# A change to a kernel

A Trainium2 kernel in raw Bass. Each change is traced through the code before it is run; then its result is given, and at the end why.

## The inputs

From the reference program:

~~~python
D_MODEL = 1024
BATCH = 1
SEQ = 1024
DEPTH = 1
D_MIX = D_MODEL
ATTN_HEADS = 8
HEAD_DIM = 64
D_ATTN = ATTN_HEADS * HEAD_DIM
D_CONV = D_MIX - D_ATTN
CONV_GROUPS = 8
CONV_K = 31
DILATED_PATTERNS = ((128, 1), (512, 4), (2048, 16))
BLK = 128
D_FF = 2816
D_IN = 3 * D_ATTN + 2 * D_CONV
EPS = 1e-6
kernel_name = "hybrid_dilated_attn_conformer_conv_macaron"
_drawn_inputs = setup_inputs
def setup_inputs(seed: int = 0) -> dict:
    key = jax.random.key(seed)
    ks = jax.random.split(key, 20)
    L = DEPTH
    def nrm(k, shape, scale):
        return jax.random.normal(k, shape, jnp.float32) * scale
    def gain(k, shape):
        return 1.0 + 0.02 * jax.random.normal(k, shape, jnp.float32)
    return {
        "x": jax.random.normal(ks[0], (BATCH, SEQ, D_MODEL), jnp.float32),
        "ffn1_norm": gain(ks[1], (L, D_MODEL)),
        "ffn1_w_gate": nrm(ks[2], (L, D_MODEL, D_FF), D_MODEL ** -0.5),
        "ffn1_w_up": nrm(ks[3], (L, D_MODEL, D_FF), D_MODEL ** -0.5),
        "ffn1_w_down": nrm(ks[4], (L, D_FF, D_MODEL), D_FF ** -0.5),
        "mix_norm": gain(ks[5], (L, D_MODEL)),
        "w_in": nrm(ks[6], (L, D_MODEL, D_IN), D_MODEL ** -0.5),
        "q_norm": gain(ks[7], (L, HEAD_DIM)),
        "k_norm": gain(ks[8], (L, HEAD_DIM)),
        "conv_w": nrm(ks[9], (L, CONV_K, D_CONV), CONV_K ** -0.5),
        "conv_b": nrm(ks[10], (L, D_CONV), 0.02),
        "conv_ln_g": gain(ks[11], (L, D_CONV)),
        "conv_ln_b": nrm(ks[12], (L, D_CONV), 0.02),
        "w_out": nrm(ks[13], (L, D_MIX, D_MODEL), D_MIX ** -0.5),
        "ffn2_norm": gain(ks[14], (L, D_MODEL)),
        "ffn2_w_gate": nrm(ks[15], (L, D_MODEL, D_FF), D_MODEL ** -0.5),
        "ffn2_w_up": nrm(ks[16], (L, D_MODEL, D_FF), D_MODEL ** -0.5),
        "ffn2_w_down": nrm(ks[17], (L, D_FF, D_MODEL), D_FF ** -0.5),
    }
def setup_inputs(seed=0):
    import zlib
    import numpy as np
    out = dict(_drawn_inputs(seed))
    spreads = {}
    factors = {'ffn1_norm': 6.081,
     'mix_norm': 5.854,
     'q_norm': 8.0,
     'k_norm': 8.0,
     'conv_b': 29.312,
     'conv_ln_g': 47.432,
     'conv_ln_b': 56.912,
     'ffn2_norm': 7.826}
    for name, (base, spread) in spreads.items():
        noise = np.random.default_rng([zlib.crc32(name.encode()), seed]).standard_normal(out[name].shape)
        drawn = base * np.exp(spread * noise) if base else spread * noise
        out[name] = __import__('jax').numpy.asarray(drawn.astype(out[name].dtype))
    for name, factor in factors.items():
        out[name] = (out[name] * factor).astype(out[name].dtype)
    return out
~~~

## The kernel

This version passes the check below. Parts that the changes do not touch are left out, as marked.

~~~python
import concourse.bass as bass
from concourse import mybir
from contextlib import ExitStack
F32 = mybir.dt.float32
F32R = mybir.dt.float32r
ALU = mybir.AluOpType
ACT = mybir.ActivationFunctionType
ds = bass.ds
P = 128
D = 1024
SEQ = 1024
DT = D // P
HALF = 512
FF = 2816
FT = FF // P
CHUNKS = FT // 2
HEADS, DH = 8, 64
PAIRS = HEADS // 2
TAPS = 31
CHAIN = TAPS + 1
EPS = 1e-6
NEG = -1e30
SLOTS = 6
UNIT = 1024
U_FFN1 = 0
# ... lines 26 to 38 stand in the diff
C_LG = C_CB + 4
C_LB = C_LG + 4
C_QG = C_LB + 4
C_KG = C_QG + 1
C_N = C_KG + 1
def build(nc, xT, stream, smalls, cols_in, ident_in, table_in, outT):
    h_spill = nc.dram_tensor("h_spill", (P, DT * SEQ), F32).ap()
    ctx = ExitStack()
    with ctx:
        def sb(name, shape, dt):
            return ctx.enter_context(nc.sbuf_tensor(name, shape, dt))
        def sem(name):
            return ctx.enter_context(nc.semaphore(name))
        xh = sb("xh", [P, 8, SEQ], F32R)
        xl = sb("xl", [P, 8, SEQ], F32R)
        h = sb("h", [P, 8, SEQ], F32)
        wraw = sb("wraw", [P, 2, UNIT], F32)
        wh = sb("wh", [P, SLOTS, UNIT], F32R)
        wl = sb("wl", [P, SLOTS, UNIT], F32R)
        ah = sb("ah", [P, 2, SEQ], F32R)
        al = sb("al", [P, 2, SEQ], F32R)
        y = sb("y", [P, 4, SEQ], F32)
        glu = sb("glu", [P, TAPS - 1 + SEQ], F32)
        tmp = sb("tmp", [P, 4, HALF], F32)
# ... lines 63 to 69 stand in the diff
        negmax = sb("negmax", [P, 32], F32)
        rowsum = sb("rowsum", [P, 32], F32)
        rowinv = sb("rowinv", [P, 32], F32)
        ps = ctx.enter_context(nc.psum_tensor("ps", [P, 8, 512], F32))
        def flat(buf, first, n):
            return buf[:, first:, :].rearrange("p a n -> p (a n)")[:, 0:n]
        def th(t):
            return slice(t * HALF, (t + 1) * HALF)
        scores = [wraw[:, 0, :], wraw[:, 1, :], flat(tmp, 0, 1024), flat(rt, 0, 1024)]
        table = flat(rt, 2, 1024)
        v_hi = [flat(ah, 0, 2048), flat(al, 0, 2048)]
        v_lo = [flat(wh, 4, 2048), flat(wl, 4, 2048)]
        V_HI = [wh[:, 0, :], wh[:, 2, :]]
        V_LO = [wh[:, 1, :], wh[:, 3, :]]
        def probs(n):
            b, k = n // 16, (n // 2) % 2
# ... lines 86 to 91 stand in the diff
        w_hi = [sem(f"w_hi{s}") for s in range(SLOTS)]
        w_lo = [sem(f"w_lo{s}") for s in range(SLOTS)]
        done = [[sem(f"done{s}_{t}") for t in range(2)] for s in range(4)]
        down_last = sem("down_last")
        gbank = [sem(f"gbank{t}") for t in range(2)]
        ubank = [sem(f"ubank{t}") for t in range(2)]
        a_hi = [sem(f"a_hi{t}") for t in range(2)]
        a_lo = [sem(f"a_lo{t}") for t in range(2)]
        down = sem("down")
        dbank = sem("dbank")
        norms = {}
        for ph in ("ffn1", "proj", "ffn2"):
            norms[ph] = {k: sem(f"{ph}_{k}") for k in ("sq", "acc", "stat", "root", "inv", "spread", "scale", "xn", "hi", "lo0", "lo1")}
# ... lines 105 to 130 left out
        pn_rdy = sem("pn_rdy")
        t_rdy = sem("t_rdy")
# ... lines 133 to 136 left out
        o_rdy = sem("o_rdy")
        mix_hi = sem("mix_hi")
        mix_lo = sem("mix_lo")
        h_back = sem("h_back")
        wobank = sem("wobank")
# ... lines 142 to 147 stand in the diff
        CREDIT = 17
        def unit(n):
            g, r = (n % 16) // 4, n % 4
            return n // 16, 7 - g if r % 2 == 0 else g, 1 - r // 2
        def raw_scores(n):
            return flat(ps, 2 * (n % 2), (unit(n)[1] + 1) * P)
        def turned(n):
            return flat(ps, 3 + 2 * (n % 2), (unit(n)[1] + 1) * P).rearrange("p (j q) -> p j q", q=P)
        def block_of(m):
            return 4 * (m // 2) + 2 + m % 2
        @block.sync
        def _(sp):
# ... lines 160 to 172 stand in the diff
                sp.wait_ge(w_lo[s - 2], 1)
                load_unit(s, s % 2)
            def ffn_loads(ph, first):
                f0, f45 = FILL[ph], FILL45[ph]
                with sp.Fori(0, CHUNKS) as i:
                    for s in (4, 5):
                        sp.wait_ge(w_lo[s - 2], i + (f0 + 1))
                        load_unit(i * 6 + (first + s), s % 2)
                    for s in range(4):
                        if s < 2:
                            sp.wait_ge(w_lo[s + 4], i + (f45 + 1))
                        else:
                            sp.wait_ge(w_lo[s - 2], i + (f0 + 2))
                        load_unit(i * 6 + (first + 6 + s), s % 2)
            def four_loads(ph, steps, first):
                f0 = FILL[ph]
                with sp.Fori(0, steps) as i:
                    for s in range(4):
                        sp.wait_ge(w_lo[(s + 2) % 4], i + (f0 + (1 if s < 2 else 2)))
                        load_unit(i * 4 + (first + 4 + s), s % 2)
# ... lines 193 to 198 left out
            sp.dma_start(table, table_in).then_inc(tab_in, 16)
            sp.wait_ge(v_l, 8)
            with sp.Fori(0, 2) as it:
                for b in range(2):
                    sp.wait_ge(pv_rdy, it * NU + (16 * b + 1))
                    for dst, src in ((V_HI[b], v_hi), (V_LO[b], v_lo)):
                        for q in range(2):
                            sp.dma_start(
                                dst.bitcast(F32).rearrange("p (t c) -> p t c", c=P)[:, 4 * q:4 * q + 4, :],
                                src[q].bitcast(F32).rearrange("p (t c) -> p t c", c=HALF)[:, :, ds(it * (2 * P) + b * P, P)],
                            ).then_inc(vs_in[b], 16)
                    sp.wait_ge(st_lo, it * 4 + (2 * b + 2))
                    k0 = 4 * b
                    qh, ql, kh = xl[:, k0, :], xl[:, k0 + 1, :], xl[:, k0 + 2, :]
                    lo, hi = slice(0, DH), slice(DH, P)
                    for dst, src in (
                        (xh[hi, k0 + 1, :], qh[hi, :]), (xh[lo, k0 + 1, :], ql[hi, :]),
                        (xh[lo, k0 + 3, :], kh[hi, :]), (xh[hi, k0 + 3, :], kh[hi, :]),
                        (xh[lo, k0, :], qh[lo, :]), (xh[hi, k0, :], ql[lo, :]),
                        (xh[lo, k0 + 2, :], kh[lo, :]), (xh[hi, k0 + 2, :], kh[lo, :]),
                    ):
                        sp.dma_start(dst.bitcast(F32), src.bitcast(F32)).then_inc(st_in[b], 16)
# ... lines 221 to 227 stand in the diff
                sp.wait_ge(dbank, 4 + DUSE["ffn2"] + 16 * (CHUNKS - 1) + q + 1)
                sp.dma_start(outT[:, d, th(t)], h[:, d, th(t)]).then_inc(stored, 16)
            sp.wait_ge(stored, 256)
# ... lines 231 to 249 stand in the diff
                    pool.tensor_tensor(wl[:, s, :], wraw[:, s % 2, :], wh[:, s, :].bitcast(F32), ALU.subtract).then_inc(w_lo[s], 1)
            pool.wait_ge(qk_n, 4 * PAIRS)
            pool.wait_ge(done[3][1], FILL["v"] + 1)
            with pool.Fori(0, 2) as it:
                for b in range(2):
                    pool.wait_ge(pv_rdy, it * NU + (16 * b + 1))
                    q_k = [h[:, ds(it * 4 + (2 * b + which), 1), :].rearrange("p a n -> p (a n)") for which in range(2)]
                    for which in range(2):
                        pool.tensor_copy(xl[:, 4 * b + 2 * which, :], q_k[which]).then_inc(st_hi, 1)
                    pool.wait_ge(st_hi, it * 4 + (2 * b + 2))
                    pool.sem_inc(carried, 1)
# ... lines 261 to 301 stand in the diff
                with act.Fori(0, CHUNKS) as i:
# ... lines 303 to 309 stand in the diff
                                for s in (4, 5):
                                    act.wait_ge(down_last, i + (f45 + 1))
                                    act.wait_ge(raw_in[s % 2], i * 48 + 16 * ((u0 + s) // 2 + 1))
                                    nc.scalar.activation(wh[:, s, :], wraw[:, s % 2, :], ACT.Copy).then_inc(w_hi[s], 1)
                            act.wait_ge(ubank[t], i * 2 + (b0 + f + 2))
                            nc.scalar.activation(ah[:, f, th(t)], tmp[:, 2 + t, :], ACT.Copy).then_inc(a_hi[t], 1)
                            if t == 1:
                                for s in (2 * f, 2 * f + 1):
                                    act.wait_ge(done[s][1], i + (f0 + 1))
                                    act.wait_ge(raw_in[s % 2], i * 48 + 16 * ((u0 + 6 + s) // 2 + 1))
                                    nc.scalar.activation(wh[:, s, :], wraw[:, s % 2, :], ACT.Copy).then_inc(w_hi[s], 1)
# ... lines 321 to 335 stand in the diff
                for t in range(2):
                    act.wait_ge(done[0][t], i + (f0 + 1))
                    act.wait_ge(ubank[t], i * 2 + (b0 + 1))
                    nc.scalar.activation(tmp[:, t, :], ps[:, 2 * t, :], ACT.Sigmoid).then_inc(gbank[t], 1)
                for s in (0, 1):
                    act.wait_ge(done[s][1], i + (f0 + 1))
                    act.wait_ge(raw_in[s % 2], i * 32 + 16 * ((U_PROJ + 4 + s) // 2 + 1))
                    nc.scalar.activation(wh[:, s, :], wraw[:, s % 2, :], ACT.Copy).then_inc(w_hi[s], 1)
                for t in range(2):
                    constants_there(act)
                    act.wait_ge(done[2][t], i + (f0 + 1))
                    nc.scalar.activation(h[:, ds(i * 2, 1), th(t)].rearrange("p a n -> p (a n)"), ps[:, 2 * t, :], ACT.Copy).then_inc(gbank[t], 1)
                    constants_there(act)
                    act.wait_ge(done[3][t], i + (f0 + 1))
                    nc.scalar.activation(h[:, ds(i * 2 + 1, 1), th(t)].rearrange("p a n -> p (a n)"), ps[:, 2 * t + 1, :], ACT.Copy).then_inc(ubank[t], 1)
                for s in (2, 3):
                    act.wait_ge(done[s][1], i + (f0 + 1))
                    act.wait_ge(raw_in[s % 2], i * 32 + 16 * ((U_PROJ + 4 + s) // 2 + 1))
                    nc.scalar.activation(wh[:, s, :], wraw[:, s % 2, :], ACT.Copy).then_inc(w_hi[s], 1)
            def v_out(tt):
                if tt in (3, 7):
                    act.wait_ge(done[3][tt // 4], FILL["v"] + 1)
# ... lines 358 to 408 left out
            with act.Fori(0, 2) as it:
# ... lines 410 to 421 left out
                for n in range(NU + LAG + 2):
                    if LAG <= n < NU + LAG:
                        probs_hi(n - LAG)
                    if n < NU:
# ... lines 426 to 428 left out
                        nc.scalar.activation(scores[n % 4][:, 0:nk], scores[n % 4][:, 0:nk], ACT.Exp, bias=negmax[:, n:n + 1],
                                             scale=-1.0, accum_out=rowsum[:, n:n + 1]).then_inc(p_rdy, 1)
# ... lines 431 to 433 left out
            act.wait_ge(ptl_rdy, 2 * NU)
            act.wait_ge(pv_rdy, 2 * NU + CREDIT)
            for s in range(2):
                act.dma_start(wraw[:, s, :], stream[U_WO + s, :, :]).then_inc(raw_in[s], 16)
            def wo_unit(s):
                act.wait_ge(raw_in[s % 2], 16 * ((U_WO + s) // 2 + 1))
                nc.scalar.activation(wh[:, s, :], wraw[:, s % 2, :], ACT.Copy).then_inc(w_hi[s], 1)
            def mix(m):
                act.wait_ge(o_rdy, 64)
                src = h[:, 2 * m, :] if m < 4 else y[:, m - 4, :]
                nc.scalar.activation(xh[:, m, :], src, ACT.Copy).then_inc(mix_hi, 1)
            for m in range(DT):
                if m == 2:
                    wo_unit(0)
                    wo_unit(1)
                mix(m)
            for s in (2, 3):
# ... lines 451 to 494 stand in the diff
                                                ALU.subtract).then_inc(a_lo[t], 1)
                    def add_down(q):
                        t, d = q // 8, q % 8
                        if q == 15:
                            dve.wait_ge(down_last, i + (f45 + 2))
                        else:
                            dve.wait_ge(down, i * 15 + (15 * d0 // 16 + q + 1))
                        nc.vector.scalar_tensor_tensor(out=h[:, d, th(t)], in0=ps[:, 4 + q % 4, :], scalar=0.5,
                                                       in1=h[:, d, th(t)], op0=ALU.mult, op1=ALU.add).then_inc(dbank, 1)
                    b_ffn = {"ffn1": 0, "ffn2": 2 * CHUNKS}[ph]
                    gated(0, 0)
                    lo_part(4, i + (f45 + 1))
                    lo_part(5, i + (f45 + 1))
                    gated(0, 1)
                    lo_part(0, i + (f0 + 2))
                    lo_part(1, i + (f0 + 2))
                    gated(1, 0)
                    gated(1, 1)
                    for q in range(16):
                        add_down(q)
                        if q == 3:
                            lo_part(2, i + (f0 + 2))
                            lo_part(3, i + (f0 + 2))
# ... lines 518 to 530 stand in the diff
            with dve.Fori(0, PAIRS) as i:
                dve.wait_ge(tapc, i * CHAIN + 1)
                for t in range(2):
                    dve.wait_ge(gbank[t], i * 2 + (b0 + 2))
                    dve.wait_ge(done[1][t], i + (f0 + 1))
                    nc.vector.tensor_tensor(glu[:, TAPS - 1 + t * HALF:TAPS - 1 + (t + 1) * HALF], tmp[:, t, :], ps[:, 2 * t + 1, :],
                                            ALU.mult).then_inc(ubank[t], 1)
                ytile = y[:, ds(i, 1), :].rearrange("p a n -> p (a n)")
                odd = flat(rt, 0, SEQ)
                for k in range(TAPS):
                    if k == 0:
                        dve.wait_ge(ubank[1], i * 2 + (b0 + 2))
                        nc.vector.tensor_scalar(ytile, glu[:, 0:SEQ], consts[:, ds(i * TAPS + C_CW, 1)], consts[:, ds(i + C_CB, 1)],
                                                ALU.mult, ALU.add).then_inc(tapc, 1)
# ... lines 545 to 547 left out
                    else:
                        total = odd if k % 2 else ytile
                        dve.wait_ge(tapc, i * CHAIN + k)
                        nc.vector.scalar_tensor_tensor(out=total, in0=glu[:, k:k + SEQ], scalar=consts[:, ds(i * TAPS + (C_CW + k), 1)],
                                                       in1=total, op0=ALU.mult, op1=ALU.add).then_inc(tapc, 1)
# ... lines 553 to 590 left out
            with dve.Fori(0, 2) as it:
# ... lines 592 to 614 left out
                def heads_out(m):
                    b, i, e = unit(block_of(m))
                    for e in range(2):
                        rows = slice(DH * e, DH * e + DH)
                        dve.wait_ge(oh_rdy, it * NU + (2 * m + e + 1))
                        nc.vector.tensor_tensor(h[rows, ds(it * 4 + 2 * b, 1), i * P:(i + 1) * P].rearrange("p a n -> p (a n)"),
                                                ps[rows, 6 + m % 2, 2 * P * e + P:2 * P * e + 2 * P],
                                                glu[rows, (m % 2) * P:(m % 2 + 1) * P], ALU.add).then_inc(o_rdy, 1)
# ... lines 623 to 632 left out
            def mix(m):
                dve.wait_ge(mix_hi, m + 1)
                src = h[:, 2 * m, :] if m < 4 else y[:, m - 4, :]
                nc.vector.tensor_tensor(xl[:, m, :], src, xh[:, m, :].bitcast(F32), ALU.subtract).then_inc(mix_lo, 1)
            f0 = FILL["wo"]
            for m in range(DT):
                if m == 2:
                    lo_part(0, f0 + 1)
                    lo_part(1, f0 + 1)
# ... lines 642 to 656 stand in the diff
            def three(out, lhs_hi, lhs_lo, rhs_hi, rhs_lo, start, stop):
                nc.tensor.matmul(out, lhs_hi, rhs_hi, start=start, stop=False)
                nc.tensor.matmul(out, lhs_hi, rhs_lo, start=False, stop=False)
                return nc.tensor.matmul(out, lhs_lo, rhs_hi, start=False, stop=stop)
            def turn_scales(bank, spread, blocks):
# ... lines 662 to 677 stand in the diff
                        pe.wait_ge(ready, d + 1)
                    c = slice(d * P, (d + 1) * P)
                    mm = three(ps[:, bank, :], wh[:, s, c], wl[:, s, c], xh[:, d, th(t)], xl[:, d, th(t)], d == 0, d == DT - 1)
                return mm
# ... lines 682 to 711 stand in the diff
            pe.sem_inc(wobank, 4)
# ... lines 713 to 734 stand in the diff
                for d in range(DT):
                    s, r = d // 2, d % 2
                    if tt == 0 and r == 0:
                        pe.wait_ge(w_lo[s], FILL["v"] + 1)
                    c = slice(tt * P, (tt + 1) * P)
                    w = slice(r * 512, (r + 1) * 512)
                    mm = three(ps[:, 4 + tt % 2, :], xh[:, d, c], xl[:, d, c], wh[:, s, w], wl[:, s, w], d == 0, d == DT - 1)
                    if tt in (3, 7) and r == 1:
                        mm.then_inc(done[s][tt // 4], 1)
                if tt not in (3, 7):
                    mm.then_inc(v_ready, 1)
            def qk_stats(j):
                pe.wait_ge(qk_sq, 2 * j + 2)
                for n in range(16):
                    mm = nc.tensor.matmul(ps[:, 6, 32 * j + 2 * n:32 * j + 2 * n + 2], flat(tmp, 0, 2048)[:, n * P:(n + 1) * P],
                                          cols[:, 1:3], start=True, stop=True)
                mm.then_inc(qk_stat, 1)
            def qk_turn(j):
                pe.wait_ge(qk_spread, j + 1)
                if j == 0:
                    for t in range(2):
                        pe.wait_ge(gbank[t], b0 + 2 * PAIRS + 1)
# ... lines 757 to 760 left out
            def ln_means(col, src, done_sem):
                for b in range(8):
                    for k in range(4):
                        mm = nc.tensor.matmul(ps[:, 6, col + b:col + b + 1], src(k)[:, b * P:(b + 1) * P], cols[:, 3:4],
# ... lines 765 to 788 left out
            with pe.Fori(0, 2) as it:
                def score(n):
# ... lines 791 to 798 left out
                    for c in range(0, nk, 512):
# ... lines 800 to 802 left out
                        mm = nc.tensor.matmul(out, xl[rows, 4 * b, q], xl[rows, 4 * b + 3, c:c + w], start=False, stop=True)
                    mm.then_inc(s_rdy, 1)
                def turn(n):
# ... lines 806 to 809 left out
                    for j in range(i + 1):
                        mm = nc.tensor.transpose(ps[:, 3 + 2 * (n % 2) + j // 4, (j % 4) * P:(j % 4 + 1) * P], scores[n % 4][:, j * P:(j + 1) * P],
                                                 ident[:, :])
                    mm.then_inc(t_rdy, 1)
                def weighted(n):
# ... lines 815 to 818 left out
                    pe.wait_ge(ptl_rdy, it * NU + (n + 1))
                    if e == 1 and m >= 2:
                        pe.wait_ge(o_rdy, it * NU + 2 * (m - 1))
                    out = ps[:, 6 + m % 2, 2 * P * e:2 * P * e + 2 * P]
                    for j in range(i + 1):
# ... lines 824 to 826 left out
                        mm = nc.tensor.matmul(out, V_LO[b][:, c], both, start=False, stop=j == i)
                    mm.then_inc(pv_rdy, 1)
                score(0)
                score(1)
                for n in range(NU + LAG + 1):
                    if n > LAG:
                        weighted(n - LAG - 1)
                    if n + 2 < NU:
                        score(n + 2)
                    if 1 <= n <= NU:
# ... lines 837 to 850 stand in the diff
    import concourse.bacc as bacc
    from concourse.bass_utils import run_bass_kernel_spmd
    w = {k: np.asarray(v) for k, v in inputs.items()}
    def columns(m):
        return m.reshape(DT, P, -1, P).transpose(2, 1, 0, 3).reshape(-1, P, UNIT)
    def ffn_units(gate, up, down):
        g, u, d = columns(gate), columns(up), down.reshape(FT, P, UNIT)
        return [x for c in range(CHUNKS) for x in (g[2 * c], u[2 * c], g[2 * c + 1], u[2 * c + 1], d[2 * c], d[2 * c + 1])]
    w_in = columns(w["w_in"][0])
    v_units = w["w_in"][0][:, 1024:1536].reshape(4, 2, P, 512).transpose(0, 2, 1, 3).reshape(4, P, UNIT)
    units = ffn_units(w["ffn1_w_gate"][0], w["ffn1_w_up"][0], w["ffn1_w_down"][0])
# ... lines 862 to 868 stand in the diff
        return v.reshape(-1, P).T
    smalls = np.concatenate([
        tiles(w["ffn1_norm"][0]), tiles(w["mix_norm"][0]), tiles(w["ffn2_norm"][0]),
        w["conv_w"][0].reshape(TAPS, 4, P).transpose(2, 1, 0).reshape(P, 4 * TAPS),
# ... lines 873 to 875 left out
    cols = np.stack([np.full(P, 1.0 / D), (head == 0) / DH, (head == 1) / DH, np.full(P, 1.0 / 512)], 1).astype(np.float32)
# ... lines 877 to 896 left out
~~~

## The check

Each version is built for the chip and then run in the instruction-level simulator with its race detector on. The run must end, and the outputs must be finite and agree with the reference within bounds. A version can fail by a data race, a semaphore race, a deadlock, NaN or inf, wrong values, a read of memory that it has not written, or a refusal by the build. The simulator fills memory that was never written with NaN and refuses most reads of bytes that still belong to an earlier tile. The race detector takes semaphore waits and drains, with what follows from them, as order. Queue order serves between TensorE's matmuls and transposes, except in the row-tile case below; on another engine it does not order a compute instruction's write after an earlier compute instruction's read, whatever the distance. It also counts as data races, when nothing orders them, two engines on one PSUM bank and 32-partition quadrant, reads included; two matmuls from different row tiles of one tiling mode into one bank and quadrant; and two Pool instructions in which different Q7 cores both read or both write the same 16 partitions, the cores being counted from each operand's start partition. A wait on an engine's compute instruction covers its earlier compute instructions. Most reads of SBUF or PSUM bytes last written under another tensor's name are refused, padding included.

## Change 1, to the kernel above

~~~diff
--- before.py
+++ after.py
@@ -26,13 +26,15 @@
 U_PROJ = U_FFN1 + 6 * CHUNKS
 U_V = U_PROJ + 4 * PAIRS
 U_WO = U_V + 4
-U_FFN2 = U_WO + DT
+U_FFN2 = U_WO + 2 * DT
 UNITS = U_FFN2 + 6 * CHUNKS + 4
-FILL = {"ffn1": 0, "proj": CHUNKS, "v": CHUNKS + 4, "wo": CHUNKS + 5, "ffn2": CHUNKS + 7}
+FILL = {"ffn1": 0, "proj": CHUNKS, "v": CHUNKS + 4, "wo": CHUNKS + 5, "ffn2": CHUNKS + 9}
 FILL45 = {"ffn1": 0, "ffn2": CHUNKS}
+SKIPPED = {"ffn1": (0, 0), "ffn2": (4, 0)}
 BANKUSE = {"ffn1": 0, "proj": 2 * CHUNKS, "ffn2": 2 * CHUNKS + 2 * PAIRS}
 DUSE = {"ffn1": 0, "ffn2": 16 * CHUNKS}
-AHEAD = {"ffn1": 4, "proj": 2, "ffn2": 2}
+AHEAD = {"ffn1": 8, "proj": 2, "ffn2": 8}
+SUMMED = {"ffn1": (7, 14), "proj": (7, 14), "ffn2": (10, 19)}
 C_G = {"ffn1": 0, "proj": 8, "ffn2": 16}
 C_CW = 24
 C_CB = C_CW + 4 * TAPS
@@ -63,7 +65,7 @@
         rt = sb("rt", [P, 4, HALF], F32)
         sm = sb("sm", [P, 160], F32)
         consts = sb("consts", [P, C_N], F32)
-        eps_col = sb("eps_col", [P, 2], F32)
+        eps_col = sb("eps_col", [P, 3], F32)
         negqg = sb("negqg", [P, 1], F32)
         cols = sb("cols", [P, 4], F32)
         ident = sb("ident", [P, P], F32)
@@ -86,6 +88,7 @@
             room = flat(wl, 2 + k, 1024) if n % 2 else flat(xl, 4 * b + 1, 2048) if k else flat(wl, 0, 2048)
             return room.rearrange("p (j a q) -> p j a q", a=2, q=P)
         eps_ready = sem("eps_ready")
+        dummy = sem("dummy")
         x_in = [[sem(f"x_in{t}_{d}") for d in range(4)] for t in range(2)]
         c_in = sem("c_in")
         raw_in = [sem(f"raw_in{r}") for r in range(2)]
@@ -142,6 +145,16 @@
         stored = sem("stored")
         def constants_there(eng):
             eng.wait_ge(c_in, 48)
+        def add_squares(eng, ph, t):
+            m = norms[ph]
+            acc = rt[:, 2 + t, :]
+            for d in range(1, DT):
+                eng.wait_ge(m["sq"], 8 * t + d + 1)
+                if d == 1:
+                    eng.tensor_tensor(acc, tmp[:, 0, :], tmp[:, 1, :], ALU.add).then_inc(m["acc"], 1)
+                else:
+                    eng.wait_ge(m["acc"], 7 * t + d - 1)
+                    eng.tensor_tensor(acc, acc, tmp[:, d % 2, :], ALU.add).then_inc(m["acc"], 1)
         block = ctx.enter_context(nc.Block())
         NU = 32
         LAG = 3
@@ -160,13 +173,13 @@
             def load_unit(n, r):
                 src = stream[ds(n, 1), :, :].rearrange("a p n -> p (a n)")
                 sp.dma_start(wraw[:, r, :], src).then_inc(raw_in[r], 16)
-            sp.dma_start(cols[:, :], cols_in).then_inc(c_in, 16)
-            sp.dma_start(consts[:, :], smalls).then_inc(c_in, 16)
-            sp.dma_start(ident[:, :], ident_in).then_inc(c_in, 16)
             for t in range(2):
                 for d in range(0, DT, 2):
                     sp.dma_start(h[:, d:d + 2, th(t)], xT[:, d:d + 2, th(t)]).then_inc(x_in[t][d // 2], 16)
                 if t == 0:
+                    sp.dma_start(cols[:, :], cols_in).then_inc(c_in, 16)
+                    sp.dma_start(consts[:, :], smalls).then_inc(c_in, 16)
+                    sp.dma_start(ident[:, :], ident_in).then_inc(c_in, 16)
                     for s in range(2):
                         load_unit(s, s)
             for s in range(2, 4):
@@ -221,7 +234,7 @@
             for d in range(DT):
                 sp.wait_ge(mix_lo, 8)
                 sp.dma_start(h[:, d, :], h_spill[:, d * SEQ:(d + 1) * SEQ]).then_inc(h_back, 16)
-            four_loads("wo", 2, U_WO)
+            four_loads("wo", 4, U_WO)
             ffn_loads("ffn2", U_FFN2)
             for q in range(16):
                 t, d = q // 8, q % 8
@@ -231,19 +244,9 @@
         @block.gpsimd
         def _(pool):
             pool.memset(glu[:, 0:TAPS - 1], 0.0).then_inc(glu_zero, 1)
-            def norm_sums(ph):
-                m = norms[ph]
-                for t in range(2):
-                    acc = rt[:, 2 + t, :]
-                    for d in range(1, DT):
-                        pool.wait_ge(m["sq"], 8 * t + d + 1)
-                        if d == 1:
-                            pool.tensor_tensor(acc, tmp[:, 0, :], tmp[:, 1, :], ALU.add).then_inc(m["acc"], 1)
-                        else:
-                            pool.wait_ge(m["acc"], 7 * t + d - 1)
-                            pool.tensor_tensor(acc, acc, tmp[:, d % 2, :], ALU.add).then_inc(m["acc"], 1)
-            norm_sums("ffn1")
-            norm_sums("proj")
+            add_squares(pool, "ffn1", 1)
+            for t in range(2):
+                add_squares(pool, "proj", t)
             with pool.Fori(0, PAIRS) as i:
                 for s in range(4):
                     pool.wait_ge(w_hi[s], i + (FILL["proj"] + 2))
@@ -261,41 +264,46 @@
                     for which in range(2):
                         pool.tensor_tensor(xl[:, 4 * b + 2 * which + 1, :], q_k[which], xl[:, 4 * b + 2 * which, :].bitcast(F32),
                                            ALU.subtract).then_inc(st_lo, 1)
-            norm_sums("ffn2")
+            m = norms["ffn2"]
+            for t in range(2):
+                acc = rt[:, 2 + t, :]
+                if t == 0:
+                    pool.wait_ge(pn_rdy, 2 * NU)
+                    pool.wait_ge(t_rdy, 2 * NU)
+                pool.memset(acc, 0.0).then_inc(m["acc"], 1)
+                with pool.Fori(0, 2) as i:
+                    for s in range(4):
+                        pool.wait_ge(m["acc"], i * 4 + (9 * t + s + 2))
+                        pool.wait_ge(m["sq"], i * 4 + (8 * t + s + 1))
+                        pool.tensor_tensor(acc, acc, tmp[:, s % 2, :], ALU.add).then_inc(m["acc"], 1)
         @block.scalar
         def _(act):
-            def norm_squares(ph):
+            def square(ph, t, d):
                 m = norms[ph]
-                for t in range(2):
-                    for d in range(DT):
-                        if ph == "ffn1":
-                            act.wait_ge(x_in[t][d // 2], 16)
-                        elif ph == "proj":
-                            act.wait_ge(dbank, 4 + 16 * (CHUNKS - 1) + 8 * t + d + 1)
-                        else:
-                            act.wait_ge(wobank, 4 + 2 * d + t + 1)
-                        q = 8 * t + d
-                        if q >= 2:
-                            act.wait_ge(m["acc"], 7 * t + d - 2 if d > 2 else (7 * t + 1 if d == 2 else 7 * t))
-                        nc.scalar.activation(tmp[:, d % 2, :], h[:, d, th(t)], ACT.Square).then_inc(m["sq"], 1)
-            def norm_rest(ph):
+                if ph == "ffn1":
+                    act.wait_ge(x_in[t][d // 2], 16)
+                else:
+                    act.wait_ge(dbank, 4 + 16 * (CHUNKS - 1) + 8 * t + d + 1)
+                if t or d >= 2:
+                    act.wait_ge(m["acc"], 7 * t + d - 2 if d > 2 else (7 * t + 1 if d == 2 else 7 * t))
+                nc.scalar.activation(tmp[:, d % 2, :], h[:, d, th(t)], ACT.Square).then_inc(m["sq"], 1)
+            def table_of_roots():
+                act.wait_ge(eps_ready, 2)
+                nc.scalar.activation(eps_col[:, 2:3], eps_col[:, 0:1], ACT.Sqrt).then_inc(dummy, 1)
+            def scales(ph, t):
                 m = norms[ph]
-                def spread(t):
-                    act.wait_ge(m["inv"], t + 1)
-                    nc.scalar.activation(rt[:, t, :].rearrange("p (b c) -> p b c", c=P),
-                                         sm[:, 4 * t:4 * t + 4].unsqueeze(2).to_broadcast([P, 4, P]), ACT.Copy).then_inc(m["spread"], 1)
-                def root(t):
-                    act.wait_ge(m["stat"], t + 1)
-                    nc.scalar.activation(sm[:, 4 * t:4 * t + 4], ps[:, 2, 4 * t:4 * t + 4], ACT.Sqrt, bias=eps_col[:, 0:1]).then_inc(m["root"], 1)
-                root(0)
-                spread(0)
-                for t in range(2):
-                    for d in range(DT):
-                        if t == 0 and d == AHEAD[ph]:
-                            root(1)
-                            spread(1)
-                        act.wait_ge(m["xn"], 8 * t + d + 1)
-                        nc.scalar.activation(xh[:, d, th(t)], tmp[:, 2 + d % 2, :], ACT.Copy).then_inc(m["hi"], 1)
+                act.wait_ge(m["stat"], t + 1)
+                nc.scalar.activation(sm[:, 4 * t:4 * t + 4], ps[:, 2, 4 * t:4 * t + 4], ACT.Sqrt, bias=eps_col[:, 0:1]).then_inc(m["root"], 1)
+                act.wait_ge(m["inv"], t + 1)
+                nc.scalar.activation(rt[:, t, :].rearrange("p (b c) -> p b c", c=P),
+                                     sm[:, 4 * t:4 * t + 4].unsqueeze(2).to_broadcast([P, 4, P]), ACT.Copy).then_inc(m["spread"], 1)
+            def norm_hi(ph, q):
+                m = norms[ph]
+                act.wait_ge(m["xn"], q + 1)
+                nc.scalar.activation(xh[:, q % 8, th(q // 8)], tmp[:, 2 + q % 2, :], ACT.Copy).then_inc(m["hi"], 1)
+            def first_weights(s):
+                act.wait_ge(raw_in[s % 2], 16 * (s // 2 + 1))
+                nc.scalar.activation(wh[:, s, :], wraw[:, s % 2, :], ACT.Copy).then_inc(w_hi[s], 1)
             def ffn(ph):
                 f0, f45, b0 = FILL[ph], FILL45[ph], BANKUSE[ph]
                 u0 = {"ffn1": U_FFN1, "ffn2": U_FFN2}[ph]
@@ -303,7 +311,7 @@
                     for f in range(2):
                         for t in range(2):
                             n = 2 * f + t
-                            act.wait_ge(done[2 * f][t], i + (f0 + 1))
+                            act.wait_ge(done[2 * f][t], i + (f0 - SKIPPED[ph][t] + 1))
                             act.wait_ge(ubank[t], i * 2 + (b0 + f + 1))
                             nc.scalar.activation(tmp[:, t, :], ps[:, 2 * t, :], ACT.Silu).then_inc(gbank[t], 1)
                             if n == 0:
@@ -321,15 +329,30 @@
             act.sem_inc(down_last, 1)
             for t in range(2):
                 act.sem_inc(ubank[t], 1)
-            act.wait_ge(eps_ready, 2)
-            norm_squares("ffn1")
-            for s in range(4):
-                act.wait_ge(raw_in[s % 2], 16 * (s // 2 + 1))
-                nc.scalar.activation(wh[:, s, :], wraw[:, s % 2, :], ACT.Copy).then_inc(w_hi[s], 1)
-            norm_rest("ffn1")
+            table_of_roots()
+            for d in range(DT):
+                square("ffn1", 0, d)
+            scales("ffn1", 0)
+            first_weights(0)
+            first_weights(1)
+            for q in range(8):
+                norm_hi("ffn1", q)
+                square("ffn1", 1, q)
+            first_weights(2)
+            first_weights(3)
+            scales("ffn1", 1)
+            for q in range(8, 16):
+                norm_hi("ffn1", q)
             ffn("ffn1")
-            norm_squares("proj")
-            norm_rest("proj")
+            table_of_roots()
+            for t in range(2):
+                for d in range(DT):
+                    square("proj", t, d)
+            scales("proj", 0)
+            for q in range(16):
+                if q == AHEAD["proj"]:
+                    scales("proj", 1)
+                norm_hi("proj", q)
             f0, b0 = FILL["proj"], BANKUSE["proj"]
             act.wait_ge(spilled, 32)
             with act.Fori(0, PAIRS) as i:
@@ -451,44 +474,68 @@
                 act.wait_ge(w_lo[s - 2], FILL["wo"] + 1)
                 act.dma_start(wraw[:, s % 2, :], stream[U_WO + s, :, :]).then_inc(raw_in[s % 2], 16)
                 wo_unit(s)
-            f0 = FILL["wo"]
+            table_of_roots()
+            m = norms["ffn2"]
+            act.sem_inc(m["acc"], 1)
+            def wo_step(i, s, t):
+                f0 = FILL["wo"] + 2 * t
+                act.wait_ge(done[s][1], i + (f0 + 1))
+                act.wait_ge(raw_in[s % 2], i * 32 + 16 * ((U_WO + 8 * t + 4 + s) // 2 + 1))
+                nc.scalar.activation(wh[:, s, :], wraw[:, s % 2, :], ACT.Copy).then_inc(w_hi[s], 1)
+                act.wait_ge(m["acc"], i * 4 + (9 * t + s + 1))
+                constants_there(act)
+                act.wait_ge(wobank, i * 4 + (4 + 8 * t + s + 1))
+                nc.scalar.activation(tmp[:, s % 2, :], h[:, ds(i * 4 + s, 1), th(t)].rearrange("p a n -> p (a n)"),
+                                     ACT.Square).then_inc(m["sq"], 1)
             with act.Fori(0, 2) as i:
                 for s in range(4):
-                    act.wait_ge(done[s][1], i + (f0 + 1))
-                    act.wait_ge(raw_in[s % 2], i * 32 + 16 * ((U_WO + 4 + s) // 2 + 1))
-                    nc.scalar.activation(wh[:, s, :], wraw[:, s % 2, :], ACT.Copy).then_inc(w_hi[s], 1)
-            norm_squares("ffn2")
-            norm_rest("ffn2")
+                    wo_step(i, s, 0)
+            for u in range(DT):
+                if u == 0:
+                    scales("ffn2", 0)
+                if u < 4:
+                    norm_hi("ffn2", 2 * u)
+                    norm_hi("ffn2", 2 * u + 1)
+                wo_step(u // 4, u % 4, 1)
+            scales("ffn2", 1)
+            for q in range(8, 16):
+                norm_hi("ffn2", q)
             ffn("ffn2")
         @block.vector
         def _(dve):
             def lo_part(s, value):
                 dve.wait_ge(w_hi[s], value)
                 nc.vector.tensor_tensor(wl[:, s, :], wraw[:, s % 2, :], wh[:, s, :].bitcast(F32), ALU.subtract).then_inc(w_lo[s], 1)
-            def norm(ph):
+            def inverse(ph, t):
                 m = norms[ph]
-                def inverse(t):
-                    dve.wait_ge(m["root"], t + 1)
-                    nc.vector.reciprocal(sm[:, 4 * t:4 * t + 4], sm[:, 4 * t:4 * t + 4]).then_inc(m["inv"], 1)
-                inverse(0)
-                for t in range(2):
-                    for d in range(DT):
-                        q = 8 * t + d
-                        if q == AHEAD[ph]:
-                            inverse(1)
+                dve.wait_ge(m["root"], t + 1)
+                nc.vector.reciprocal(sm[:, 4 * t:4 * t + 4], sm[:, 4 * t:4 * t + 4]).then_inc(m["inv"], 1)
+            def norm(ph, first, last):
+                m = norms[ph]
+                for q in range(first, last + 1):
+                    if q < last:
+                        t, d = q // 8, q % 8
+                        if q == AHEAD[ph] and ph == "proj":
+                            inverse(ph, 1)
                         dve.wait_ge(m["scale"], t + 1)
+                        if q >= 2:
+                            dve.wait_ge(m[f"lo{(q - 2) // 8}"], (q - 2) % 8 + 1)
                         g = C_G[ph] + d
                         nc.vector.scalar_tensor_tensor(out=tmp[:, 2 + d % 2, :], in0=h[:, d, th(t)], scalar=consts[:, g:g + 1],
                                                        in1=ps[:, 3 + 4 * t, :], op0=ALU.mult, op1=ALU.mult).then_inc(m["xn"], 1)
-                        dve.wait_ge(m["hi"], q + 1)
+                    if q > first:
+                        t, d = (q - 1) // 8, (q - 1) % 8
+                        dve.wait_ge(m["hi"], q)
                         nc.vector.tensor_tensor(xl[:, d, th(t)], tmp[:, 2 + d % 2, :], xh[:, d, th(t)].bitcast(F32),
                                                 ALU.subtract).then_inc(m[f"lo{t}"], 1)
+                if last == 16:
+                    dve.wait_ge(m["lo1"], 8)
             def ffn(ph):
                 f0, f45, b0, d0 = FILL[ph], FILL45[ph], BANKUSE[ph], DUSE[ph]
                 with dve.Fori(0, CHUNKS) as i:
                     def gated(f, t):
                         dve.wait_ge(gbank[t], i * 2 + (b0 + f + 2))
-                        dve.wait_ge(done[2 * f + 1][t], i + (f0 + 1))
+                        dve.wait_ge(done[2 * f + 1][t], i + (f0 - SKIPPED[ph][t] + 1))
                         nc.vector.tensor_tensor(tmp[:, 2 + t, :], tmp[:, t, :], ps[:, 2 * t + 1, :], ALU.mult).then_inc(ubank[t], 1)
                         dve.wait_ge(a_hi[t], i * 2 + (b_ffn + f + 1))
                         nc.vector.tensor_tensor(al[:, f, th(t)], tmp[:, 2 + t, :], ah[:, f, th(t)].bitcast(F32),
@@ -518,13 +565,20 @@
             dve.sem_inc(tapc, 1)
             nc.vector.memset(eps_col[:, 0:1], EPS).then_inc(eps_ready, 1)
             nc.vector.memset(eps_col[:, 1:2], 64 * EPS).then_inc(eps_ready, 1)
+            add_squares(dve, "ffn1", 0)
+            inverse("ffn1", 0)
+            lo_part(0, 1)
+            lo_part(1, 1)
             dve.wait_ge(c_in, 48)
+            norm("ffn1", 0, 8)
+            lo_part(2, 1)
+            lo_part(3, 1)
+            inverse("ffn1", 1)
+            norm("ffn1", 8, 16)
             nc.vector.tensor_scalar(negqg[:, :], consts[:, C_QG:C_QG + 1], -0.125, None, ALU.mult).then_inc(qg_neg, 1)
-            for s in range(4):
-                lo_part(s, 1)
-            norm("ffn1")
             ffn("ffn1")
-            norm("proj")
+            inverse("proj", 0)
+            norm("proj", 0, 16)
             f0, b0 = FILL["proj"], BANKUSE["proj"]
             dve.wait_ge(qg_neg, 1)
             dve.wait_ge(glu_zero, 1)
@@ -642,15 +696,24 @@
                 mix(m)
             for s in (2, 3):
                 lo_part(s, f0 + 1)
+            def wo_step(i, s, t):
+                f0 = FILL["wo"] + 2 * t
+                dve.wait_ge(done[s][1], i + (f0 + 1))
+                dve.wait_ge(h_back, 16 * DT)
+                tile = h[:, ds(i * 4 + s, 1), th(t)].rearrange("p a n -> p (a n)")
+                nc.vector.tensor_tensor(tile, ps[:, 4 + s, :], tile, ALU.add).then_inc(wobank, 1)
+                lo_part(s, i + (f0 + 2))
             with dve.Fori(0, 2) as i:
                 for s in range(4):
-                    for t in range(2):
-                        dve.wait_ge(done[s][t], i + (f0 + 1))
-                        dve.wait_ge(h_back, 16 * DT)
-                        tile = h[:, ds(i * 4 + s, 1), th(t)].rearrange("p a n -> p (a n)")
-                        nc.vector.tensor_tensor(tile, ps[:, 4 + (2 * s + t) % 4, :], tile, ALU.add).then_inc(wobank, 1)
-                    lo_part(s, i + (f0 + 2))
-            norm("ffn2")
+                    wo_step(i, s, 0)
+            for u in range(DT):
+                if u == 0:
+                    inverse("ffn2", 0)
+                if u < 4:
+                    norm("ffn2", 2 * u, 2 * u + 2)
+                wo_step(u // 4, u % 4, 1)
+            inverse("ffn2", 1)
+            norm("ffn2", 8, 16)
             ffn("ffn2")
         @block.tensor
         def _(pe):
@@ -662,16 +725,17 @@
                 for b in range(blocks):
                     mm = nc.tensor.transpose(ps[:, bank + b // 4, (b % 4) * P:(b % 4 + 1) * P], spread[:, b * P:(b + 1) * P], ident[:, :])
                 return mm
-            def norm_stats(ph):
+            def norm_stats(ph, t):
                 m = norms[ph]
-                for t in range(2):
-                    pe.wait_ge(m["acc"], 7 * (t + 1))
-                    for b in range(4):
-                        mm = nc.tensor.matmul(ps[:, 2, 4 * t + b:4 * t + b + 1], rt[:, 2 + t, b * P:(b + 1) * P], cols[:, 0:1],
-                                              start=True, stop=True)
-                    mm.then_inc(m["stat"], 1)
-                    pe.wait_ge(m["spread"], t + 1)
-                    turn_scales(3 + 4 * t, rt[:, t, :], 4).then_inc(m["scale"], 1)
+                pe.wait_ge(m["acc"], SUMMED[ph][t])
+                for b in range(4):
+                    mm = nc.tensor.matmul(ps[:, 2, 4 * t + b:4 * t + b + 1], rt[:, 2 + t, b * P:(b + 1) * P], cols[:, 0:1],
+                                          start=True, stop=True)
+                mm.then_inc(m["stat"], 1)
+            def norm_scales(ph, t):
+                m = norms[ph]
+                pe.wait_ge(m["spread"], t + 1)
+                turn_scales(3 + 4 * t, rt[:, t, :], 4).then_inc(m["scale"], 1)
             def column(bank, s, t, ready=None):
                 for d in range(DT):
                     if ready is not None:
@@ -682,30 +746,37 @@
             def ffn(ph):
                 f0, f45, b0, d0 = FILL[ph], FILL45[ph], BANKUSE[ph], DUSE[ph]
                 b_ffn = {"ffn1": 0, "ffn2": 2 * CHUNKS}[ph]
-                with pe.Fori(0, CHUNKS) as i:
+                def chunk(i, k):
+                    first = k == 0
                     for f in range(2):
                         for t in range(2):
-                            ready = norms[ph][f"lo{t}"] if f == 0 else None
-                            pe.wait_ge(gbank[t], i * 2 + (b0 + f + 1))
+                            if first and f == 0 and t == 1:
+                                norm_stats(ph, 1)
+                                norm_scales(ph, 1)
+                            ready = norms[ph][f"lo{t}"] if first and f == 0 else None
+                            pe.wait_ge(gbank[t], i * 2 + (b0 + 2 * k + f + 1))
                             if t == 0:
-                                pe.wait_ge(w_lo[2 * f], i + (f0 + 1))
+                                pe.wait_ge(w_lo[2 * f], i + (f0 + k + 1))
                             column(2 * t, 2 * f, t, ready).then_inc(done[2 * f][t], 1)
-                            pe.wait_ge(ubank[t], i * 2 + (b0 + f + 1))
+                            pe.wait_ge(ubank[t], i * 2 + (b0 + 2 * k + f + 1))
                             if t == 0:
-                                pe.wait_ge(w_lo[2 * f + 1], i + (f0 + 1))
+                                pe.wait_ge(w_lo[2 * f + 1], i + (f0 + k + 1))
                             column(2 * t + 1, 2 * f + 1, t).then_inc(done[2 * f + 1][t], 1)
                     for q in range(16):
                         t, d = q // 8, q % 8
                         if q == 0:
-                            pe.wait_ge(w_lo[4], i + (f45 + 1))
-                            pe.wait_ge(w_lo[5], i + (f45 + 1))
+                            pe.wait_ge(w_lo[4], i + (f45 + k + 1))
+                            pe.wait_ge(w_lo[5], i + (f45 + k + 1))
                         if d == 0:
-                            pe.wait_ge(a_lo[t], i * 2 + (b_ffn + 2))
-                        pe.wait_ge(dbank, i * 16 + (d0 + q + 1))
+                            pe.wait_ge(a_lo[t], i * 2 + (b_ffn + 2 * k + 2))
+                        pe.wait_ge(dbank, i * 16 + (d0 + 16 * k + q + 1))
                         c = slice(d * P, (d + 1) * P)
                         for f in range(2):
                             mm = three(ps[:, 4 + q % 4, :], wh[:, 4 + f, c], wl[:, 4 + f, c], ah[:, f, th(t)], al[:, f, th(t)], f == 0, f == 1)
                         mm.then_inc(down_last if q == 15 else down, 1)
+                chunk(0, 0)
+                with pe.Fori(0, CHUNKS - 1) as i:
+                    chunk(i, 1)
             for t in range(2):
                 pe.sem_inc(gbank[t], 1)
             pe.sem_inc(dbank, 4)
@@ -713,22 +784,31 @@
             pe.sem_inc(pv_rdy, CREDIT)
             pe.sem_inc(s_rdy, CREDIT)
             pe.wait_ge(c_in, 48)
-            norm_stats("ffn1")
+            norm_stats("ffn1", 0)
+            norm_scales("ffn1", 0)
             ffn("ffn1")
-            norm_stats("proj")
+            norm_stats("proj", 0)
+            norm_scales("proj", 0)
             f0, b0 = FILL["proj"], BANKUSE["proj"]
-            with pe.Fori(0, PAIRS) as i:
+            def projections(i, k):
+                first = k == 0
                 for part in range(2):
                     for t in range(2):
-                        ready = norms["proj"][f"lo{t}"] if part == 0 else None
-                        pe.wait_ge(gbank[t], i * 2 + (b0 + part + 1))
+                        if first and part == 0 and t == 1:
+                            norm_stats("proj", 1)
+                            norm_scales("proj", 1)
+                        ready = norms["proj"][f"lo{t}"] if first and part == 0 else None
+                        pe.wait_ge(gbank[t], i * 2 + (b0 + 2 * k + part + 1))
                         if t == 0:
-                            pe.wait_ge(w_lo[2 * part], i + (f0 + 1))
+                            pe.wait_ge(w_lo[2 * part], i + (f0 + k + 1))
                         column(2 * t, 2 * part, t, ready).then_inc(done[2 * part][t], 1)
-                        pe.wait_ge(ubank[t], i * 2 + (b0 + part + 1))
+                        pe.wait_ge(ubank[t], i * 2 + (b0 + 2 * k + part + 1))
                         if t == 0:
-                            pe.wait_ge(w_lo[2 * part + 1], i + (f0 + 1))
+                            pe.wait_ge(w_lo[2 * part + 1], i + (f0 + k + 1))
                         column(2 * t + 1, 2 * part + 1, t).then_inc(done[2 * part + 1][t], 1)
+            projections(0, 0)
+            with pe.Fori(0, PAIRS - 1) as i:
+                projections(i, 1)
             def v_rows(tt):
                 if tt >= 2:
                     pe.wait_ge(v_l, tt - 1)
@@ -837,14 +917,19 @@
                         turn(n - 1)
             f0 = FILL["wo"]
             pe.wait_ge(o_rdy, 64)
+            def wo_unit(i, s, t):
+                pe.wait_ge(w_lo[s], i + (f0 + 2 * t + 1))
+                pe.wait_ge(wobank, i * 4 + (8 * t + s + 1))
+                column(4 + s, s, t, mix_lo if t == 0 and s == 0 else None).then_inc(done[s][1], 1)
             with pe.Fori(0, 2) as i:
                 for s in range(4):
-                    pe.wait_ge(w_lo[s], i + (f0 + 1))
-                    for t in range(2):
-                        pe.wait_ge(wobank, i * 8 + (2 * s + t + 1))
-                        ready = mix_lo if s == 0 and t == 0 else None
-                        column(4 + (2 * s + t) % 4, s, t, ready).then_inc(done[s][t], 1)
-            norm_stats("ffn2")
+                    wo_unit(i, s, 0)
+            for u in range(DT):
+                wo_unit(u // 4, u % 4, 1)
+                if u == 0:
+                    norm_stats("ffn2", 0)
+                elif u == 1:
+                    norm_scales("ffn2", 0)
             ffn("ffn2")
 def kernel(**inputs):
     import numpy as np
@@ -862,7 +947,7 @@
     for p in range(PAIRS):
         units += [w_in[16 + p], w_in[12 + p], w_in[p], w_in[4 + p]]
     units += list(v_units)
-    units += list(columns(w["w_out"][0]))
+    units += list(columns(w["w_out"][0])) * 2
     units += ffn_units(w["ffn2_w_gate"][0], w["ffn2_w_up"][0], w["ffn2_w_down"][0])
     units += [np.zeros((P, UNIT), np.float32)] * 4
     def tiles(v):
~~~

### Trace

1. The diff, hunk by hunk.
- Constants: `U_FFN2 = U_WO + 2 * DT`, `FILL["ffn2"]` +2, new `SKIPPED` and `SUMMED`; `AHEAD` becomes 8, 2, 8 for ffn1, proj, ffn2.
- `eps_col` gets a third column; new semaphore `dummy`.
- `add_squares(eng, ph, t)`: `tmp[0:2]`, `rt[2+t]`, semaphores `sq` and `acc`.
- SP: constant loads moved behind the first half of x; `four_loads("wo", 4, ...)`.
- Pool: ffn1 sums only for t=1, proj for both, ffn2 as a memset and a loop on `acc`.
- ScalarE: `square`, `table_of_roots`, `scales`, `norm_hi`, `first_weights`; ffn1 interleaved; proj keeps `AHEAD["proj"]`; w_out in two passes.
- VectorE: `inverse`, software-pipelined `norm(ph, first, last)`, ffn1 sums for t=0, two w_out passes.
- TensorE: `norm_stats` and `norm_scales` per t; the t=1 calls move inside the peeled first trip of `ffn` and `projections`; w_out in two passes, banks 4 to 7.
- Host: `columns(w_out) * 2`.

2. Unit numbers and fills. `U_PROJ` = 66, `U_V` = 82, `U_WO` = 86, `U_FFN2` = 102, and the host lists 16 w_out units. Four slots over 16 units give fills 17 to 20, so ffn2 starts at fill 21 = `FILL["ffn2"]` + 1 with `FILL["ffn2"]` = 20. `done[s][1]` reaches 11 + 4 + 1 + 4 = 20. `done[s][0]` gets none from w_out and stands at 16, which is 20 - `SKIPPED["ffn2"][0]`. The counts agree.

3. ffn1, t=0. The `acc` increments come from VectorE (7), then Pool (7). Can they mix? `square("ffn1", 1, 0)` waits `acc` >= 7, and Pool's first add for t=1 waits `sq` >= 10, so Pool's increments follow all of VectorE's. `SUMMED` is 7 and 14. Closed.

4. ffn1 start on four engines. TensorE waits `acc` >= 7, writes bank 2, increments `stat`. ScalarE `scales("ffn1", 0)` takes the root, VectorE `inverse("ffn1", 0)` follows, ScalarE spreads, TensorE turns into bank 3. ScalarE then does `first_weights(0)` and `(1)`, VectorE `lo_part(0, 1)` and `(1, 1)`, which also release SP's loads of units 2 and 3. VectorE then enters `norm("ffn1", 0, 8)`, which asks nothing of t=1.

5. Does the moved t=1 statistic hang ffn1? TensorE's `column(0, 0, 0, ready)` needs `lo0` up to 8. ScalarE runs `norm_hi("ffn1", q)` for q = 0..7, each followed by a t=1 square, whose waits reach only SP's loads of x, VectorE's finished t=0 sums and Pool's sums. VectorE reaches `lo0` = 8 at q = 8 of the norm loop, where `q < last` is false and only the low part runs. TensorE finishes columns 0 and 1 (credits on `gbank[0]` and `ubank[0]`), then `norm_stats(ph, 1)` waits `acc` >= 14. ScalarE is by then at `scales("ffn1", 1)`, after `first_weights(3)`. VectorE is at `inverse("ffn1", 1)`. No cycle: t=1 scales come after all eight t=0 high parts.

6. Banks there: `norm_stats(ph, 1)` writes bank 2 after the read by root(0), covered by `spread` 1. Column 2 is written after `scale` 2 and `lo1`, thus after root(1). Bank 3's last t=0 read precedes `lo0` = 8; bank 7 is read until `lo1` = 8, before any down projection. The `tmp[2 + d % 2]` reuse is guarded by the wait on `lo` of q - 2, and that low part itself waited on `hi`. Closed.

7. proj, with the same question. TensorE runs `norm_stats("proj", 0)`, `norm_scales("proj", 0)`, then `projections(0, 0)`. At part 0, t = 0, the condition `first and part == 0 and t == 1` is false, so it goes to `column(0, 0, 0, ready)` with `ready = norms["proj"]["lo0"]`, waiting in turn for `lo0` >= 1, 2, ... 8. Only afterwards, at t = 1, does it issue `norm_stats("proj", 1)`, the sole source of `stat` = 2 for this phase.

8. ScalarE in proj: all 16 squares (Pool sums them; no wait on TensorE), `scales("proj", 0)`, then q = 0 and 1 of `norm_hi`. At q = 2, `if q == AHEAD["proj"]: scales("proj", 1)` comes before `norm_hi("proj", 2)`. Its first line is `act.wait_ge(m["stat"], t + 1)`, i.e. `stat` >= 2.

9. VectorE in proj: `inverse("proj", 0)`, then `norm("proj", 0, 16)`. q = 0: `xn` = 1. q = 1: `xn` = 2, then `hi` >= 1 and the low part of tile 0, `lo0` = 1. q = 2: `inverse(ph, 1)` is reached first and waits `root` >= 2, which ScalarE gives only inside `scales("proj", 1)` after `stat` 2. `lo0` stays at 1.

10. Can anything break it? TensorE stands at d = 1, waiting `lo0` >= 2. VectorE stands at `root` >= 2, ScalarE at `stat` >= 2, TensorE owes `stat` 2. No other instruction increments these semaphores, and TensorE's waits sit in its own stream ahead of the statistics matmul. The pull-ahead that the Trainium skill's TensorE page gives is of LDWEIGHTS only; MATMULs keep program order, so the later one cannot pass. Pool's sums for t=1 do complete, but that does not help. The three engines form a closed cycle on every schedule. The old `norm_stats` finished both t before any column, which is why lookahead 2 worked before.

11. ffn2, briefly. There `AHEAD` is not used: `inverse("ffn2", 1)` and `scales("ffn2", 1)` come after the t=0 norm. `acc` counts: 1 (ScalarE) + 1 memset + 8 adds = 10, then 9 more = 19, matching `SUMMED`. `act.sem_inc(m["acc"], 1)` and Pool's memset increment are not ordered with each other: Pool waits only on `pn_rdy` and `t_rdy`. ScalarE's wait for `acc` >= 1 could thus be met by either, a possible semaphore race, but it lies after attention and is never reached by ScalarE.

12. Weighing. The proj cycle of steps 7 to 10 is certain and is met right after the first FFN, before the ffn2 `acc` doubt. Nothing in ffn1 fails first in the printed lines. The forecast is a hang in the projection norm: TensorE on `lo0` >= 2, VectorE on `root` >= 2, ScalarE on `stat` >= 2.

Verdict before the run: it deadlocks (chance of passing: 2 in 100).

### Result

The version deadlocked.

~~~text
DeadlockException: Deadlock detected!
simulate(): machine quiescent with 57 timeline(s) still parked — deadlock:
  core 0 I-1869: parked on SemWait { wait: SyncWait { sync_type: semaphore, id: 158, ant_name: Some("proj_root"), wait_mode: sem_ge_imm, wait_value: Some(2), wait_reg: None }, receive_overhead_ns: 7 }
  core 0 I-4067: parked on SemWait { wait: SyncWait { sync_type: semaphore, id: 164, ant_name: Some("proj_lo0"), wait_mode: sem_ge_imm, wait_value: Some(2), wait_reg: None }, receive_overhead_ns: 29 }
~~~

## Trying a fix

Steps 7 to 10 found it: `proj_root` parked at 2 and `proj_lo0` at 2. The t=1 root and inverse must follow tile 7's low part, so lookahead becomes 8 and the Vector norm splits there. Step 11's unordered `acc` increments are ordered by a Pool wait.

~~~diff
--- before.py
+++ after.py
@@ -34,5 +34,5 @@
 BANKUSE = {"ffn1": 0, "proj": 2 * CHUNKS, "ffn2": 2 * CHUNKS + 2 * PAIRS}
 DUSE = {"ffn1": 0, "ffn2": 16 * CHUNKS}
-AHEAD = {"ffn1": 8, "proj": 2, "ffn2": 8}
+AHEAD = {"ffn1": 8, "proj": 8, "ffn2": 8}
 SUMMED = {"ffn1": (7, 14), "proj": (7, 14), "ffn2": (10, 19)}
 C_G = {"ffn1": 0, "proj": 8, "ffn2": 16}
@@ -271,4 +271,5 @@
                     pool.wait_ge(pn_rdy, 2 * NU)
                     pool.wait_ge(t_rdy, 2 * NU)
+                    pool.wait_ge(m["acc"], 1)
                 pool.memset(acc, 0.0).then_inc(m["acc"], 1)
                 with pool.Fori(0, 2) as i:
@@ -579,5 +580,6 @@
             ffn("ffn1")
             inverse("proj", 0)
-            norm("proj", 0, 16)
+            norm("proj", 0, 8)
+            norm("proj", 8, 16)
             f0, b0 = FILL["proj"], BANKUSE["proj"]
             dve.wait_ge(qg_neg, 1)
~~~

`norm("proj", 0, 8)` ends with `lo0` at 8 before `inverse(ph, 1)` asks for `root` 2, and ScalarE's eight high parts precede `stat` 2, so TensorE can finish both t=0 columns and issue the statistic. With 8 alone the inverse would still precede tile 7's low part. The Pool wait needs only ScalarE's credit, so it adds no cycle. The remaining risk is a fault in the w_out passes that the hang hid; the printed counts there agree. Chance of passing: 82 in 100.

The patched version passed the check.

The run confirms the cure of the hang; no chip ran the patched version. The projection gives up its lookahead of 2: `inverse(ph, 1)` now follows `lo0` = 8, as the moved statistic requires. The Pool wait was not tested alone and has no part in curing the hang. It puts the memset's increment after ScalarE's `sem_inc`, the increment that meets ScalarE's wait for 1.

## Why change 1 failed

The rule is in the code: each engine's waits block its own later instructions. A statistic placed behind TensorE's t = 0 columns therefore cannot feed work that those columns still need. The Trainium skill's TensorE page reorders only LDWEIGHTS, with MATMULs in program order. Before the change the lookahead was safe, because `norm_stats` did both t before any column. A chip would hang too (not run).

The trace in hindsight. The forecast was right, and by the true cause. Steps 7 to 10 decided it. The message confirms the waits of VectorE and TensorE; ScalarE's wait follows from the code.

Step 11's doubt about a semaphore race was not sound. ScalarE's own `act.sem_inc(m["acc"], 1)` stands ahead of its wait for 1, so that wait never depends on Pool's memset, and Pool's first add waits for 2, which needs both increments. In the printed lines of change 1 the memset's increment is ordered neither after that wait nor after the increment that meets it, and here it need not be, because that wait never depends on it. The failing run says nothing about this, and the passing run had the added Pool wait, so it does not test those lines without it.

To carry over. When a producer's second-half work is moved behind its waits on the first half, check every consumer that looks ahead into the second half: it must give every first-half signal that the producer still waits for before it waits for anything the moved work gives.
